# A change to a kernel

A Trainium2 kernel in raw Bass. Each change is traced through the code before it is run; then its result is given, and at the end why.

## The inputs

From the reference program:

~~~python
D_MODEL = 1024
BATCH = 1
SEQ = 256
DEPTH = 1
SSM_WIDTH = D_MODEL // 2
SSM_GROUP = 16
SSM_GROUPS = SSM_WIDTH // SSM_GROUP
SSM_STATE = 64
DT_MIN = 1e-3
DT_MAX = 1e-1
ATTN_HEADS = 8
HEAD_DIM = 64
ATTN_WIDTH = ATTN_HEADS * HEAD_DIM
MOBA_BLOCK = 256
MOBA_TOPK = 3
Q_CHUNK = 64
ROPE_THETA = 500000.0
ROT_DIM = HEAD_DIM // 4
IN_WIDTH = SSM_WIDTH + 3 * ATTN_WIDTH + 2 * D_MODEL
N_EXPERTS = 32
TOP_K = 4
D_FF = D_MODEL
SWIGLU_LIMIT = 7.0
SWIGLU_ALPHA = 1.702
EXPERT_ROWS = 256
RMS_EPS = 1e-5
kernel_name = 'hybrid_s5_moba_moe_block'
_drawn_inputs = setup_inputs
def setup_inputs(seed: int = 0) -> dict:
    key = jax.random.key(seed)
    ks = jax.random.split(key, 32)
    f32 = jnp.float32
    L, D, G, P, C = DEPTH, D_MODEL, SSM_GROUPS, SSM_STATE, SSM_GROUP
    def nrm(k, shape, scale):
        return jax.random.normal(k, shape, f32) * scale
    u01 = jax.random.uniform(ks[8], (L, G), f32)
    return {
        'x': nrm(ks[0], (BATCH, SEQ, D), 1.0),
        'c': nrm(ks[1], (BATCH, D), 1.0),
        'w_ada': nrm(ks[2], (L, D, 6 * D), D ** -0.5),
        'b_ada': nrm(ks[3], (L, 6 * D), 0.01),
        'g_mix': 1.0 + nrm(ks[4], (L, D), 0.01),
        'w_in': nrm(ks[5], (L, D, IN_WIDTH), D ** -0.5),
        'ssm_a_re': -0.5 + nrm(ks[6], (L, G, P), 0.01),
        'ssm_a_im': math.pi * jnp.arange(P, dtype=f32) + nrm(ks[7], (L, G, P), 0.01),
        'ssm_log_dt': math.log(DT_MIN) + u01 * (math.log(DT_MAX) - math.log(DT_MIN)),
        'ssm_b_re': nrm(ks[9], (L, G, P, C), (2 * C) ** -0.5),
        'ssm_b_im': nrm(ks[10], (L, G, P, C), (2 * C) ** -0.5),
        'ssm_c_re': nrm(ks[11], (L, G, C, P), (2 * P) ** -0.5),
        'ssm_c_im': nrm(ks[12], (L, G, C, P), (2 * P) ** -0.5),
        'ssm_d': nrm(ks[13], (L, SSM_WIDTH), 1.0),
        'w_glu': nrm(ks[14], (L, SSM_WIDTH, 2 * D), SSM_WIDTH ** -0.5),
        'w_attn_o': nrm(ks[15], (L, ATTN_WIDTH, D), ATTN_WIDTH ** -0.5),
        'w_out': nrm(ks[16], (L, D, D), D ** -0.5),
        'g_ffn': 1.0 + nrm(ks[17], (L, D), 0.01),
        'w_router': nrm(ks[18], (L, D, N_EXPERTS), D ** -0.5),
        'b_router': nrm(ks[19], (L, N_EXPERTS), 0.01),
        'w_gu': nrm(ks[20], (L, N_EXPERTS, D, 2 * D_FF), D ** -0.5),
        'b_gu': nrm(ks[21], (L, N_EXPERTS, 2 * D_FF), 0.01),
        'w_down': nrm(ks[22], (L, N_EXPERTS, D_FF, D), D_FF ** -0.5),
        'b_down': nrm(ks[23], (L, N_EXPERTS, D), 0.01),
        'g_final': 1.0 + nrm(ks[24], (D,), 0.01),
    }
def setup_inputs(seed=0):
    import zlib
    import numpy as np
    out = dict(_drawn_inputs(seed))
    spreads = {}
    factors = {'g_mix': 6.193,
     'ssm_a_re': 64.0,
     'ssm_log_dt': 20.947,
     'ssm_b_re': 22.472,
     'ssm_b_im': 32.195,
     'ssm_c_re': 25.152,
     'ssm_c_im': 22.018,
     'b_gu': 40.565,
     'b_down': 56.534,
     'g_final': 33.396,
     'ssm_a_im': 5.989,
     'g_ffn': 6.719,
     'b_router': 6.316}
    for name, (base, spread) in spreads.items():
        noise = np.random.default_rng([zlib.crc32(name.encode()), seed]).standard_normal(out[name].shape)
        drawn = base * np.exp(spread * noise) if base else spread * noise
        out[name] = jnp.asarray(drawn.astype(out[name].dtype))
    for name, factor in factors.items():
        out[name] = (out[name] * factor).astype(out[name].dtype)
    return out
~~~

## The kernel

This version passes the check below. Parts that the changes do not touch are left out, as marked.

~~~python
from contextlib import ExitStack
import numpy as np
import concourse.bass as bass
from concourse import mybir
F32 = mybir.dt.float32
I32 = mybir.dt.int32
ALU = mybir.AluOpType
ACT = mybir.ActivationFunctionType
AX = mybir.AxisListType
P = 128
D = 1024
T = 256
TT = T // P
KD = D // P
W = D // 2
KW = W // P
# ... lines 17 to 20 left out
CAP = 64
# ... lines 22 to 32 left out
C_ID, C_TRI, C_SLOT, C_TRI32, C_ID32, C_Q, C_E, C_MB, C_MC, C_SL = 0, 128, 256, 320, 352, 384, 400, 401, 403, 405
C_COS, C_SIN, C_ROT, C_CAUSAL = 408, 664, 920, 1048
C_ALL = 1432
BF16 = mybir.dt.bfloat16
R_C, R_GMIX, R_D, R_ADA, R_WIDE, R_GFFN, R_ALL = 0, 8, 16, 20, 36, 68, 76
WIDE_ROWS = (R_ALL - R_WIDE) // 2
SH1, SC1, GT1, SH2, SC2, GT2 = (8 * j for j in range(6))
def constants():
    c = np.zeros((P, C_ALL), np.float32)
    p = np.arange(P)
    c[:, C_ID:C_ID + P] = np.eye(P)
# ... lines 44 to 67 left out
def build(nc, x, c, w_ada, b_ada, g_mix, w_in, a_re, a_im, log_dt, b_re, b_im, c_re, c_im, ssm_d,
          w_glu, w_attn_o, w_out, g_ffn, w_router, b_router, w_gu, b_gu, w_down, b_down, g_final,
# ... lines 70 to 73 left out
    def sem(name):
        return ctx.enter_context(nc.semaphore(name))
    ring = sb("ring", [P, SLOTS, SLOT])
    x_tok = sb("x_tok", [P, TT, D])
    xn_tok = sb("xn_tok", [P, TT, D])
    hT = sb("hT", [P, KD, T])
    cst = sb("cst", [P, C_ALL])
    ones = sb("ones", [P, P])
    cols = sb("cols", [P, R_ALL])
# ... lines 83 to 88 left out
    ident = cst[:, C_ID:C_ID + P]
    zone = sb("zone", [P, 21504])
# ... lines 91 to 97 left out
    qT = cut(KW * T).rearrange("p (m t) -> p m t", m=KW)
    kT = cut(KW * T).rearrange("p (m t) -> p m t", m=KW)
    oT = cut(KW * T).rearrange("p (m t) -> p m t", m=KW)
    v_tok = cut(TT * W).rearrange("p (i n) -> p i n", i=TT)
    uT = cut(KW * T).rearrange("p (m t) -> p m t", m=KW)
# ... lines 103 to 105 left out
    BT = cut(2 * KW * P).rearrange("p (r m n) -> p r m n", r=2, m=KW)
    CT = cut(2 * KW * P).rearrange("p (r m n) -> p r m n", r=2, m=KW)
    gates = z.rearrange("p b r n -> p (b r n)")
    gate_mix, gate_ffn = gates[:, 0:D], gates[:, D:D + D // 2]
# ... lines 110 to 113 left out
    gluT = ecos.rearrange("p s t -> p (s t)")[:, 0:KW * T].rearrange("p (m t) -> p m t", m=KW)
    yaT = ecos.rearrange("p s t -> p (s t)")[:, 1024:3072].rearrange("p (m t) -> p m t", m=KD)
    sigb = ecos.rearrange("p s t -> p (s t)")[:, 3072:4096].rearrange("p (m t) -> p m t", m=KW)
# ... lines 117 to 134 left out
    def stored(k):
        return slice(P * (KW * (k % 2) + k // 2), P * (KW * (k % 2) + k // 2) + P)
# ... lines 137 to 140 left out
    rows = raw[0:R_WIDE, 3 * P:4 * P]
    wide_rows = raw[0:WIDE_ROWS, 4 * P:6 * P]
    b_in = kT.rearrange("p m t -> p (m t)")[:, 0:512].rearrange("p (r s c) -> p r s c", r=2, s=ST)
    c_in = oT.rearrange("p m t -> p (m t)")[:, 0:512].rearrange("p (r m n) -> p r m n", r=2, m=KW)
# ... lines 145 to 148 left out
    Cblk = blk[:, 1024:2048].rearrange("p (r m q n) -> p r m q n", r=2, m=KW, q=2)
# ... lines 150 to 165 left out
    wr2 = ptmp[:, 256:512].rearrange("p (k e) -> p k e", k=KD)
    gfin = xn_tok[:, 0, :]
    poswt, pickwT = xn_tok[:, 1, 0:2 * T], xn_tok[:, 1, 2 * T:3 * T]
    brow = cst[:, C_COS:C_COS + D]
    rowT = brow[3 * EXPERTS:P, 0:2 * T].rearrange("p (j t) -> p j t", j=2)
    wr = probs[:, 0:256].rearrange("p (k e) -> p k e", k=KD)
    rt = probs[:, 256:640].rearrange("p (j i e) -> p j i e", j=6, i=TT)
    lg = probs[:, 640:704].rearrange("p (i e) -> p i e", i=TT)
    brt = probs[:, 704:736]
    top = probs[:, 736:752].rearrange("p (i n) -> p i n", i=TT)
    rs = probs[:, 752:760].rearrange("p (i n) -> p i n", i=TT)
    chunk = probs[:, 760:768]
    hot = sb("hot", [P, 3, 48])
    posI = sb("posI", [P, TT, COLS])
    slotI = sb("slotI", [P, COLS])
    itab = sb("itab", [1, 48], I32)
    icnt = sb("icnt", [1, 2], I32)
    ps = ctx.enter_context(nc.psum_tensor("ps", [P, 8, 512], F32))
    arrived = [sem(f"arrived{s}") for s in range(SLOTS)]
# ... lines 185 to 190 stand in the diff
        probsT_up probsT_sb o_up o_sb mod2_sb row_up row_sb y_skip gelu sig_ga sig_gb sigb_set ya_set
        yb_used merged out_up x1 sq2 xn2 x2T_up h2_sb logit_up top_set ex_set sel_set pos_up pos_sb pos_half rT_up
        rT_sb extra_set cum_up hot_set item_up item_sb hotb_set pick_set hg_up hg_sb gated sig_set
        act_set y_sb pw_up pw_sb pwT_set actT_up actT_sb comb_up comb_add sq3 fin_out
        curve_set angle_set pick_half hg_half up_c gate_s xh_set xr_set xm_set rstd_set
        x_split scale1_set turn turned row_max sqsum2 lnD lnA lnP
        cond_half ada_used Bsum_set mask_set phase_hi scale2_set hgl_up hgl_sb sums_set""".split()
    S = {n: sem(n) for n in names}
    def linker(eng, s):
        count = [0]
        def link(ins):
            count[0] += 1
            ins.then_inc(s, 1)
            eng.wait_ge(s, count[0])
        return link
    def square(eng, link, n, own):
        a, b = ecos[:, own, n // 2:n // 2 + 1], esin[:, own, n // 2:n // 2 + 1]
        c1, s1 = ecos[:, own, n + 1:n + 2], esin[:, own, n + 1:n + 2]
        link(eng.tensor_tensor(c1, a, a, ALU.mult))
# ... lines 210 to 216 left out
            shape = [P, w, n - 1]
            cn, sn = (e[:, s:s + w, n:n + 1].to_broadcast(shape) for e in (ecos, esin))
            ct, st = ecos[:, s:s + w, 1:n], esin[:, s:s + w, 1:n]
            t0, t1 = (scratch[r][:, 0:w * (n - 1)].rearrange("p (s t) -> p s t", s=w) for r in range(2))
            link(eng.tensor_tensor(t0, ct, cn, ALU.mult))
            link(eng.tensor_tensor(t1, st, sn, ALU.mult))
            link(eng.tensor_tensor(ecos[:, s:s + w, n + 1:2 * n], t0, t1, ALU.subtract))
            link(eng.tensor_tensor(t0, ct, sn, ALU.mult))
            link(eng.tensor_tensor(t1, st, cn, ALU.mult))
            link(eng.tensor_tensor(esin[:, s:s + w, n + 1:2 * n], t0, t1, ALU.add))
    LOW, HIGH = slice(0, ST // 2), slice(ST // 2, ST)
    def first_phase(eng, link, own):
        link(eng.memset(ecos[:, own, 0:1], 1.0))
        link(eng.memset(esin[:, own, 0:1], 0.0))
        link(eng.tensor_copy(ecos[:, own, 1:2], sprm[:, 1, own].unsqueeze(2)))
        link(eng.tensor_copy(esin[:, own, 1:2], sprm[:, 2, own].unsqueeze(2)))
    def kp(w):
        return w.rearrange("(k p) n -> p k n", p=P)
    ada, win, glu, wao, wo = kp(w_ada[0]), kp(w_in[0]), kp(w_glu[0]), kp(w_attn_o[0]), kp(w_out[0])
# ... lines 236 to 244 stand in the diff
    use_order += several("ao", 0, 1) + several("glu", 0, 1, 2, 3) + several("out", 0, 1, 2, 3)
    done = {o: n + 1 for n, o in enumerate(use_order)}
    USED = len(use_order)
    def source(kind, n):
        if kind == "first":
            half, sc, k4 = n // 4, n % 4 // 2, n % 2
            return ada[:, 4 * k4:4 * k4 + 4, D * sc + W * half:D * sc + W * half + W]
        if kind == "ada":
            return ada[:, n % KD:n % KD + 1, 2 * D * (1 + n // KD):2 * D * (2 + n // KD)]
        if kind == "in":
            return win[:, 4 * (n % 2):4 * (n % 2) + 4, W * (n // 2):W * (n // 2) + W]
        if kind == "ao":
            return wao[:, :, W * n:W * n + W]
        if kind == "glu":
            j = (0, 2, 1, 3)[n]
            return glu[:, :, W * j:W * j + W]
        return wo[:, 2 * n:2 * n + 2, :]
    PROJ_BANK = (0, 2, 0, 2, 0, 0, 0, 4)
    ROT_BANK = (2, 0)
# ... lines 264 to 280 left out
    with nc.Block() as block:
        @block.sync
        def _(sp):
            sp.dma_start(rows[R_C:R_C + KD, :], c.rearrange("a (k p) -> (a k) p", p=P)).then_inc(S["rows_in"], 16)
            sp.dma_start(ident, const[:, C_ID:C_ID + P]).then_inc(S["rows_in"], 16)
            sp.dma_start(x_tok[:, :, :], x[0].rearrange("(i p) d -> p i d", p=P)).then_inc(S["x_in"], 16)
            def wait_free(n):
                if n >= SLOTS:
                    kind, number = order[n - SLOTS]
                    if kind == "ada":
# ... lines 291 to 293 left out
            def load_piece(n):
                kind, number = order[n]
# ... lines 296 to 298 left out
            def gu_rows(e):
                return w_gu[0, bass.ds(e, 1)].rearrange("e (a p b) n -> p (e a) b n", p=P, b=2)
            def dn_rows(e):
                return w_down[0, bass.ds(e, 1)].rearrange("e (h p q) n -> p (e h) q n", h=2, p=P)
            def load_gu(e, par, j):
                sp.dma_start(gu_slot(par, j), gu_rows(e)[:, j]).then_inc(gu_in[GU_PIECES * par + j], 16)
            def load_dn(e, j):
                sp.dma_start(dn_slot(j), dn_rows(e)[:, j]).then_inc(dn_in[j], 16)
            def half_gu(e, j, b):
                sp.dma_start(gu_slot(e, j)[:, b:b + 1, :], gu_rows(e)[:, j, b:b + 1]).then_inc(gu_in[GU_PIECES * e + j], 16)
            def half_dn(j, b):
                sp.dma_start(dn_slot(j)[:, 2 * b:2 * b + 2, :], dn_rows(0)[:, j, 2 * b:2 * b + 2]).then_inc(dn_in[j], 16)
            for n in range(place["in", 3] + 1):
                load_piece(n)
            sp.dma_start(cst[:, P:], const[:, P:]).then_inc(S["const_in"], 16)
            for r, (b, cc) in enumerate(((b_re, c_re), (b_im, c_im))):
                sp.dma_start(b_in[:, r], b[0].rearrange("(s q) p c -> (q p) s c", q=2)).then_inc(S["const_in"], 16)
                sp.dma_start(c_in[:, r], cc[0].rearrange("(m g) c p -> (g c) m p", m=KW)).then_inc(S["const_in"], 16)
            for n in range(place["in", 3] + 1, place["glu", 0]):
# ... lines 318 to 328 stand in the diff
            for n in range(place["out", 0], PRE):
                load_piece(n)
            for j in range(4):
                wait_free(PRE + j)
                half_gu(0, 2 + j // 2, j % 2)
            for j in range(4):
                wait_free(PRE + 4 + j)
                half_dn(j // 2, j % 2)
            sp.wait_ge(S["merged"], 2)
            half_gu(1, 0, 0), half_gu(1, 0, 1), half_gu(1, 1, 1)
            for j in range(4):
                wait_free(PRE + 8 + j)
                half_gu(1, 2 + j // 2, j % 2)
            half_gu(1, 1, 0)
            def next_gu(i, e, par):
                for j in range(GU_PIECES):
                    sp.wait_ge(w_used, i * PASS + (USED - 2 * PASS + j + 1))
                    load_gu(e, par, j)
            def next_dn(i, e):
# ... lines 348 to 359 left out
                next_gu(2 * q + 1, 2 * q + 1, 1)
            next_dn(EXPERTS - 1, EXPERTS - 1)
            sp.wait_ge(S["item_sb"], 5)
            count = sp.value_load(icnt[0:1, 0:1], min_val=EXPERTS, max_val=ITEMS)
            with sp.If(count > EXPERTS):
                with sp.Fori(EXPERTS // 2, (ITEMS + 1) // 2) as q:
                    for par in range(2):
                        with sp.If(2 * q + par < count):
                            e = sp.value_load(itab[0:1, bass.ds(2 * q + par, 1)], min_val=0, max_val=EXPERTS - 1)
                            next_gu(2 * q + par, e, par)
                            next_dn(2 * q + par, e)
            for i in range(TT):
                sp.wait_ge(S["fin_out"], i + 1)
                sp.dma_start(out[0, P * i:P * i + P, :], x_tok[:, i, :]).then_inc(S["out_stored"], 16)
            sp.wait_ge(S["out_stored"], 16 * TT)
        @block.tensor
        def _(pe):
            mm = nc.tensor.matmul
            def take(kind, number):
# ... lines 379 to 390 stand in the diff
                w = slot(take("first", a), 4)
                for kk in range(4):
                    k = 4 * k4 + kk
                    for j in range(4):
                        last = mm(ps[32 * j:32 * j + 32, 5 + half, P * sc:P * sc + P], condb[:, k, :], w[:, kk, P * j:P * j + P],
                                  start=(k == 0), stop=(k == KD - 1), skip_group_check=True)
                last.then_inc(w_used, 1)
            def first_columns(half):
                pe.wait_ge(S["modrow_sb"], half + 1)
                for cb in range(2):
                    last = nc.tensor.transpose(ps[:, 5 + half, P * cb:P * cb + P], first_row[half][:, P * cb:P * cb + P], ident)
                last.then_inc(S["modT_up"], 1)
            def x_columns(half):
                for k in range(4 * half, 4 * half + 4):
# ... lines 405 to 422 stand in the diff
                b = PROJ_BANK[g]
                if h == 0 and part[0] == 0:
                    if g == 0:
                        pe.wait_ge(S["sprm_sb"], 1)
                    elif g == 1:
                        pe.wait_ge(S["hD_sb"], 2)
                        pe.wait_ge(S["hA_sb"], 2)
                    elif g < 4:
                        pe.wait_ge(S["proj_sb"], g - 1)
                        if g == 3:
                            pe.wait_ge(S["rot_read"], 1)
                    elif g == 4:
                        pe.wait_ge(S["rot_read"], 2)
                    elif g < 7:
                        pe.wait_ge(S["proj_sb"], g)
                    else:
                        pe.wait_ge(S["scanned"], 8 * KW)
                for kk in part:
                    k = 4 * h + kk
# ... lines 442 to 452 left out
            def b_u(j):
                if j == 0:
                    pe.wait_ge(S["proj_sb"], 1)
                    pe.wait_ge(S["BT_sb"], 1)
                    pe.wait_ge(S["CT0_sb"], 1)
                else:
                    pe.wait_ge(S["scanned"], 4 * j)
                for r in range(2):
                    for q in range(2):
                        s = 2 * j + q
                        a = 32 * (s % 4)
                        last = mm(ps[:, 4 + q, T * r:T * r + T], BT[a:a + 32, r, s // 4, :], uT[a:a + 32, s // 4, :],
                                  start=True, stop=True, skip_group_check=True)
                last.then_inc(S["bu_up"], 1)
# ... lines 467 to 478 left out
            def b_columns():
                pe.wait_ge(S["mod1_sb"], 2)
                for r in range(2):
                    pe.wait_ge(S["Bblk_set"], 2 * r + 2)
                    for m in range(KW):
# ... lines 484 to 486 left out
            def c_columns(r):
# ... lines 488 to 490 left out
                for m in range(KW):
# ... lines 492 to 494 left out
            def rotate(src, n):
                pe.wait_ge(S["proj_sb"], 2 + n)
                pe.wait_ge(S["const_in"], 80)
                for m in range(KW):
                    last = mm(ps[:, ROT_BANK[n] + m // 2, (m % 2) * T:(m % 2) * T + T], cst[:, C_ROT:C_ROT + P], src[:, m, :],
# ... lines 500 to 534 left out
            proj(0, 0)
            first_products(4)
            for kk in range(3):
                proj(1, 0, (kk,))
                first_products(5 + kk)
            proj(1, 0, (3,))
            first_columns(1)
            proj(0, 1)
            proj(1, 1)
            proj(2, 0)
            b_columns()
            rotate(qT, 0)
            c_columns(0)
            c_columns(1)
            proj(2, 1, (0,))
            b_u(0)
            proj(2, 1, (1, 2, 3))
            proj(3, 0, (0,))
            rotate(kT, 1)
# ... lines 554 to 562 stand in the diff
                    b_u(2 * p + 3)
                proj(4 + p, 1, (0, 1))
                probs_columns(p)
                proj(4 + p, 1, (2, 3))
                weigh(p)
                if 2 * p + 4 < 8:
                    b_u(2 * p + 4)
            def modulation_products(n):
                pe.wait_ge(S["ada_used"], KD * n)
                pe.wait_ge(S["ones_set"], 1)
                for j in range(4):
                    last = mm(ps[32 * j:32 * j + 32, MOD_BANK[n], :], ones[:, 0:32], ada_sum[n][:, 512 * j:512 * j + 512],
                              start=True, stop=True, skip_group_check=True)
                last.then_inc(S["row_up"], 1)
            def modulation_columns(n):
                pe.wait_ge(S["modrow_sb"], 2 + n)
                for cb in range(4):
                    last = nc.tensor.transpose(ps[:, MOD_BANK[n], P * cb:P * cb + P], modrow.rearrange("p (a n b) -> p a b n", a=2, b=2)[:, cb // 2, cb % 2, :], ident)
                last.then_inc(S["modT_up"], 1)
            def gate_row(n):
                pe.wait_ge(S["mod2_sb"], n + 1)
                for k in range(KD):
                    t = (GT1, GT2)[n] + k
                    rows, bank = (slice(0, P), 6 + k // 4) if n == 0 else (slice(CAP * (k // 4), CAP * (k // 4) + CAP), 2)
                    own = ps[rows, bank, 2 * P * (k // 2 % 2):2 * P * (k // 2 % 2) + 2 * P].rearrange("p (n b) -> p b n", b=2)[:, k % 2]
                    last = mm(own, mod[:, t:t + 1].to_broadcast([P, rows.stop - rows.start]), ident, start=True, stop=True, skip_group_check=True)
                last.then_inc(S["row_up"], 1)
            for n in range(2):
                w = slot(take("ao", n), 4)
# ... lines 592 to 595 left out
                for kk in range(KW):
                    pe.wait_ge(S["o_sb"], kk + 1)
                    for m in range(4):
                        last = mm(ps[:, 2 * n + m // 2, (m % 2) * T:(m % 2) * T + T], w[:, kk, P * m:P * m + P], oT[:, kk, :],
                                  start=(kk == 0 and m % 2 == 0), stop=(kk == KW - 1), skip_group_check=True)
                last.then_inc(w_used, 1)
            pe.wait_ge(S["y_skip"], KW)
            modulation_products(1)
            pe.wait_ge(S["gelu"], 1)
            for n, b in enumerate((4, 6, 0, 2)):
                w = slot(take("glu", n), 4)
# ... lines 607 to 612 left out
                for kk in range(KW):
                    for m in range(4):
                        last = mm(ps[:, b + m // 2, (m % 2) * T:(m % 2) * T + T], w[:, kk, P * m:P * m + P], gluT[:, kk, :],
                                  start=(kk == 0 and m % 2 == 0), stop=(kk == KW - 1), skip_group_check=True)
# ... lines 617 to 647 left out
            tri = cst[:, C_TRI:C_TRI + P]
# ... lines 649 to 670 left out
            for h in range(2):
                for n in range(4):
# ... lines 673 to 690 left out
                    w = slot(place["out", n], 2)
# ... lines 692 to 737 left out
            def further_items():
# ... lines 739 to 746 left out
                for a in range(0, P, EXPERTS):
                    mm(ps[a:a + EXPERTS, 6, 1:2], cst[0:EXPERTS, C_TRI32:C_TRI32 + EXPERTS], chunk[0:EXPERTS, 3:4], start=True,
# ... lines 749 to 761 left out
                mm(ps[0:1, 6, 8:8 + ITEMS], cst[:, C_E:C_E + 1], hot[:, 0, 0:ITEMS], start=True, stop=True,
# ... lines 763 to 780 left out
            def item(i, par, turn, first=False):
# ... lines 782 to 787 left out
                for j in range(GU_PIECES):
# ... lines 789 to 794 left out
                    for kk in range(2):
                        for b in range(2):
                            for h in range(2):
                                last = mm(ps[CAP * h:CAP * h + CAP, b, :], hg[:, 2 * j + kk, :],
                                          w[:, kk, D * b + 512 * h:D * b + 512 * h + 512],
# ... lines 800 to 831 left out
                    for q in range(4):
                        if j == 0 and q % 2 == 0:
                            pe.wait_ge(S["actT_sb"], i * 2 + (q // 2 + 1))
                        for h in range(2):
                            last = mm(ps[CAP * h:CAP * h + CAP, 3, :], actT[:, q, j, :], w[:, q, 512 * h:512 * h + 512],
                                      start=False, stop=(j == DN_PIECES - 1 and q == 3), skip_group_check=True)
                    last.then_inc(w_used, 1)
            item(0, 0, 1, first=True)
            count = pe.value_load(icnt[0:1, 0:1], min_val=EXPERTS, max_val=ITEMS)
            with pe.Fori(0, EXPERTS // 2 - 1) as q:
                item(2 * q + 1, 1, q + 1)
                item(2 * q + 2, 0, q + 2)
            item(EXPERTS - 1, 1, EXPERTS // 2)
            with pe.If(count > EXPERTS):
                with pe.Fori(EXPERTS // 2, (ITEMS + 1) // 2) as q:
                    for par in range(2):
                        with pe.If(2 * q + par < count):
                            item(2 * q + par, par, q + 1)
            combine(count, 0), combine(count, 1)
# ... lines 851 to 865 stand in the diff
            nc.scalar.activation(ldt[:, :], ldt[:, :], ACT.Exp).then_inc(S["curve_set"], 1)
            act.wait_ge(S["angle_set"], 1)
            nc.scalar.activation(sprow[:, 0, :], sprow[:, 5, :], ACT.Exp).then_inc(S["curve_set"], 1)
            act.wait_ge(S["angle_set"], 2)
            nc.scalar.activation(sprow[:, 2, :], sprow[:, 6, :], ACT.Sin).then_inc(S["curve_set"], 1)
            nc.scalar.activation(sprow[:, 7, :], sprow[:, 6, :], ACT.Sin, scale=0.5).then_inc(S["curve_set"], 1)
            act.wait_ge(S["x_in"], 16)
            act.wait_ge(S["lnD"], 1)
            for i in range(TT):
                link(nc.scalar.activation(hT[:, 4 * i:4 * i + 4, :].rearrange("p k t -> p (k t)"), x_tok[:, i, :], ACT.Square,
                                          accum_out=stat[:, 0, i:i + 1]))
# ... lines 877 to 882 stand in the diff
                act.wait_ge(S["scale1_set"], half + 1)
                act.wait_ge(S["xT_up"], half + 1)
                for k in (4 * half + 2, 4 * half + 3):
                    nc.scalar.activation(hT[:, k, :], xT_bank(k), ACT.Identity,
                                         bias=mod[:, SH1 + k:SH1 + k + 1], scale=scale1[:, k:k + 1]).then_inc(S["hA_sb"], 1)
            first_row_copy(0)
            first_hidden(0)
            first_row_copy(1)
            first_hidden(1)
            def projected(g, dst):
                b = PROJ_BANK[g]
                act.wait_ge(w_used, done["in", 2 * g + 1])
                nc.scalar.copy(dst, ps[:, b:b + 2, :].rearrange("p b (m t) -> p (b m) t", t=dst.shape[2])).then_inc(S["proj_sb"], 1)
            def head_pair(p):
                act.wait_ge(S["negmax"], p + 1)
                for h in range(2):
                    for j, (a, b) in enumerate(((0, P), (P, 3 * P))):
                        c = 2 * j + h
                        nc.scalar.activation(prob[:, h, a:b], ps[:, 2 + h, a:b], ACT.Exp, bias=mx[:, p % 2, c:c + 1],
# ... lines 902 to 914 left out
            for r in range(2):
                for q in range(2):
                    nc.scalar.activation(Cblk[:, r, :, q, :], c_in[:, r], ACT.Copy,
                                         scale=cst[:, C_MC + q:C_MC + q + 1]).then_inc(S[f"Cblk{r}_set"], 1)
            for r in range(2):
                act.wait_ge(S["Bsum_set"], r + 1)
                for q in range(2):
                    nc.scalar.activation(Bblk[:, r, :, q, :], b_sum(r), ACT.Copy,
                                         scale=cst[:, C_MB + q:C_MB + q + 1]).then_inc(S["Bblk_set"], 1)
# ... lines 924 to 941 left out
            for j in range(2):
                act.dma_start(brow[EXPERTS * j:EXPERTS * j + EXPERTS, :], b_gu[0, :, D * j:D * j + D]).then_inc(S["late_in"], 16)
            act.dma_start(brow[2 * EXPERTS:3 * EXPERTS, :], b_down[0]).then_inc(S["late_in"], 16)
            act.wait_ge(S["y_skip"], KW)
# ... lines 946 to 954 left out
            def sigmoid_b(h):
                act.wait_ge(w_used, done["glu", 2 * h + 1])
# ... lines 957 to 969 left out
            nc.scalar.activation(stat[:, 1, 0:1], stat[:, 0, 0:1], ACT.Sqrt, bias=stat[:, 3, 0:1], scale=1.0 / D).then_inc(S["sq2"], 1)
# ... lines 971 to 981 left out
            nc.scalar.activation(mx[:, 0, 2:3], mx[:, 0, 0:1], ACT.Identity, bias=stat[:, 3, 0:1], scale=1.0 / D).then_inc(S["sqsum2"], 1)
# ... lines 983 to 989 left out
            nc.scalar.activation(stat[:, 1, 1:2], mx[:, 0, 1:2], ACT.Sqrt, bias=mx[:, 0, 2:3], scale=1.0 / D).then_inc(S["sq2"], 1)
# ... lines 991 to 1002 left out
            act.dma_start(gfin, g_final.rearrange("(a d) -> a d", a=1).to_broadcast([P, D])).then_inc(S["gfin_in"], 16)
# ... lines 1004 to 1027 left out
            for i in range(TT):
                act.wait_ge(S["comb_add"], count * 4 + (2 * i + 2))
                nc.scalar.activation(late[:, D * i:D * i + D], x_tok[:, i, :], ACT.Square,
                                     accum_out=stat[:, 0, i:i + 1]).then_inc(S["sqsum2"], 1)
                act.wait_ge(S["sqsum2"], 5 + i)
                nc.scalar.activation(stat[:, 1, i:i + 1], stat[:, 0, i:i + 1], ACT.Sqrt, bias=stat[:, 3, 0:1], scale=1.0 / D).then_inc(S["sq3"], 1)
        @block.gpsimd
        def _(pool):
# ... lines 1036 to 1049 left out
            nc.gpsimd.tensor_copy(maskb, cst[:, C_CAUSAL:C_CAUSAL + P]).then_inc(S["mask_set"], 1)
# ... lines 1051 to 1054 left out
                xr, xi = xs[:, b, 0, :].rearrange("p (s t) -> p s t", s=2), xs[:, b, 1, :].rearrange("p (s t) -> p s t", s=2)
                t = ptmp[:, :].rearrange("p (s t) -> p s t", s=2)
                pool.wait_ge(S["scanned"], 4 * j + 4)
                if j == 0:
                    pool.wait_ge(S["phases"], 1)
                if j >= 2:
                    pool.wait_ge(S["xs_read"], j // 2)
                link(nc.gpsimd.tensor_tensor(xr, zr, cs, ALU.mult))
                link(nc.gpsimd.tensor_tensor(t, zi, sn, ALU.mult))
                link(nc.gpsimd.tensor_tensor(xr, xr, t, ALU.subtract))
                link(nc.gpsimd.tensor_tensor(xi, zr, sn, ALU.mult))
                link(nc.gpsimd.tensor_tensor(t, zi, cs, ALU.mult))
                nc.gpsimd.tensor_tensor(xi, xi, t, ALU.add).then_inc(S["xs_set"], 1)
                pool.wait_ge(S["xs_set"], j + 1)
        @block.vector
        def _(dve):
            link = linker(dve, S["lnD"])
            V = nc.vector
            link(V.memset(stat[:, 3, :], EPS))
# ... lines 1074 to 1080 stand in the diff
            V.tensor_copy(condb[:, :, :], cond[:, :].unsqueeze(2).to_broadcast([P, KD, 32])).then_inc(S["cond_set"], 1)
            dve.wait_ge(S["curve_set"], 1)
            dve.wait_ge(S["ssm_in"], 48)
            dtb = ldt[:, :].unsqueeze(2).to_broadcast([ST, 2, N])
            def mod_group(ap, n):
                return ap[:, 2 * KD * n:2 * KD * (n + 1)].rearrange("p (j c) -> p c j", j=4)
            def modT(bank):
                return ps[:, bank, :].rearrange("p (c j r) -> p c j r", c=4, j=4)[:, :, :, 0]
            def first_part(ap, half):
                return ap[:, 0:2 * KD].rearrange("p (s h j) -> p s h j", s=2, h=2)[:, :, half, :]
            def firstT(half):
                return ps[:, 5 + half, 0:T].rearrange("p (s j r) -> p s j r", s=2, j=4)[:, :, :, 0]
            def row(j):
                return sprow[:, j, :]
            def two(ap):
                return ap.rearrange("s (q n) -> s q n", q=2)
            V.tensor_tensor(two(row(5)), two(are[:, :]), dtb, ALU.mult).then_inc(S["angle_set"], 1)
            link(V.tensor_tensor(two(row(6)), two(aim[:, :]), dtb, ALU.mult))
            link(V.tensor_scalar(row(8), row(6), 1.0 / TWO_PI, ROUND, ALU.mult, ALU.add))
# ... lines 1100 to 1103 left out
                rest -= parts[-1]
            for part in parts + [rest]:
                link(V.scalar_tensor_tensor(row(6), row(8), -float(part), row(6), ALU.mult, ALU.add))
            V.tensor_scalar(row(6), row(6), float(np.float32(3.1415925)), -float(np.float32(3.1415925)), ALU.min, ALU.max).then_inc(S["angle_set"], 1)
            dve.wait_ge(S["curve_set"], 4)
            link(V.tensor_tensor(row(1), row(7), row(7), ALU.mult))
            link(V.tensor_scalar(row(1), row(1), -2.0, 1.0, ALU.mult, ALU.add))
            link(V.tensor_tensor(row(8), row(0), row(1), ALU.mult))
            link(V.tensor_tensor(row(9), row(0), row(2), ALU.mult))
            link(V.tensor_scalar(row(8), row(8), -1.0, None, ALU.add))
            link(V.tensor_tensor(row(10), are[:, :], are[:, :], ALU.mult))
            link(V.tensor_tensor(row(11), aim[:, :], aim[:, :], ALU.mult))
            link(V.tensor_tensor(row(10), row(10), row(11), ALU.add))
            link(V.reciprocal(row(10), row(10)))
            dve.wait_ge(S["sq1"], 1)
            link(V.reciprocal(stat[:, 2, :], stat[:, 1, :]))
            for i in range(TT):
                V.tensor_scalar(xn_tok[:, i, :], x_tok[:, i, :], stat[:, 2, i:i + 1], None, ALU.mult).then_inc(S["xn1"], 1)
            link(V.tensor_tensor(row(11), row(8), are[:, :], ALU.mult))
# ... lines 1123 to 1128 stand in the diff
            V.tensor_tensor(row(4), row(11), row(10), ALU.mult).then_inc(S["ssm_rows"], 1)
            dve.wait_ge(S["sprm_up"], 1)
            V.tensor_copy(sprm[:, :, :].rearrange("p j s -> p (j s)"), ps[:, 0, P:P + 5 * ST]).then_inc(S["sprm_sb"], 1)
            dve.wait_ge(S["sprm_sb"], 1)
            def first_modulation(half):
                dve.wait_ge(S["modT_up"], half + 1)
                V.tensor_tensor(first_part(mod, half), firstT(half), first_part(cols[:, R_ADA:R_ADA + 2 * KD], half),
                                ALU.add).then_inc(S["mod1_sb"], 1)
                dve.wait_ge(S["mod1_sb"], half + 1)
                k4 = slice(4 * half, 4 * half + 4)
                V.scalar_tensor_tensor(scale1[:, k4], mod[:, SC1 + 4 * half:SC1 + 4 * half + 4], 1.0,
                                       cols[:, R_GMIX + 4 * half:R_GMIX + 4 * half + 4], ALU.add, ALU.mult).then_inc(S["scale1_set"], 1)
                dve.wait_ge(S["scale1_set"], half + 1)
                dve.wait_ge(S["xT_up"], half + 1)
                for k in (4 * half, 4 * half + 1):
                    V.tensor_scalar(hT[:, k, :], xT_bank(k), scale1[:, k:k + 1],
                                    mod[:, SH1 + k:SH1 + k + 1], ALU.mult, ALU.add).then_inc(S["hD_sb"], 1)
# ... lines 1146 to 1154 stand in the diff
            level(T // 4)
            dve.wait_ge(S["const_in"], 80)
            cr = sprm[:, 3, :].unsqueeze(2).to_broadcast([P, ST, C])
            ci = sprm[:, 4, :].unsqueeze(2).to_broadcast([P, ST, C])
            t0, t1 = (tmp[:, j, T:2 * T].rearrange("p (s c) -> p s c", s=ST) for j in range(2))
            for r in range(2):
                link(V.tensor_tensor(t0, b_in[:, r], cr, ALU.mult))
                link(V.tensor_tensor(t1, b_in[:, 1 - r], ci, ALU.mult))
                V.tensor_tensor(b_sum(r), t0, t1, ALU.subtract if r == 0 else ALU.add).then_inc(S["Bsum_set"], 1)
                dve.wait_ge(S["Bsum_set"], r + 1)
            level(T // 2)
            V.engine_nop().then_inc(S["phases"], 1)
            def rotary(n):
                dst = (qT, kT)[n]
                cos, sin = (cst[:, c:c + T].unsqueeze(1).to_broadcast([P, 2, T]) for c in (C_COS, C_SIN))
                dve.wait_ge(S["rot_up"], n + 1)
                for b in range(2):
                    t = tmp[:, b, :].rearrange("p (m t) -> p m t", m=2)
                    own = dst[:, 2 * b:2 * b + 2, :]
# ... lines 1174 to 1224 left out
            def skip(m):
                dve.wait_ge(S["xs_read"], m + 1)
                V.scalar_tensor_tensor(uT[:, m, :], uT[:, m, :], cols[:, R_D + m:R_D + m + 1],
                                       ps[:, 6, (m % 2) * T:(m % 2) * T + T], ALU.mult, ALU.add).then_inc(S["y_skip"], 1)
            def modulation(n):
                dve.wait_ge(S["modT_up"], n + 2)
                V.tensor_tensor(mod_group(mod, n), modT(MOD_BANK[n]), mod_group(cols[:, R_ADA:R_ADA + 6 * KD], n),
                                ALU.add).then_inc(S["mod2_sb"], 1)
                dve.wait_ge(S["mod2_sb"], n)
                if n == 2:
                    V.scalar_tensor_tensor(scale2[:, :], mod[:, SC2:SC2 + KD], 1.0, cols[:, R_GFFN:R_GFFN + KD], ALU.add, ALU.mult).then_inc(S["scale2_set"], 1)
                    dve.wait_ge(S["scale2_set"], 1)
            def ada_part(a):
                k, n = a % KD, 1 + a // KD
                at = place["ada", a]
                dve.wait_ge(arrived[at % SLOTS], 16 * (at // SLOTS + 1))
                if a == 0:
                    dve.wait_ge(S["xs_set"], 2 * KW)
# ... lines 1243 to 1263 left out
            def attended(h):
                dve.wait_ge(S["sig_gb"], 1)
                dve.wait_ge(w_used, done["ao", h])
# ... lines 1267 to 1296 left out
            V.tensor_copy(hot[:, 0, 0:EXPERTS], cst[:, C_ID32:C_ID32 + EXPERTS]).then_inc(S["pos_sb"], 1)
# ... lines 1298 to 1326 left out
            slots = cst[:, C_SLOT:C_SLOT + CAP]
# ... lines 1328 to 1332 left out
            add_rows_of(0, 0, D, ps[:, 4:6, :].rearrange("p b n -> p (b n)"))
# ... lines 1334 to 1360 left out
            def first_modulated(half):
# ... lines 1362 to 1367 left out
                else:
                    dve.wait_ge(S["turn"], 4 * 2 * KW + 1)
# ... lines 1370 to 1405 left out
            iq = cst[:, C_Q:C_Q + OVER]
# ... lines 1407 to 1414 left out
            V.tensor_copy(slotI[:, 0:EXPERTS], cst[:, C_SL:C_SL + 1].to_broadcast([P, EXPERTS])).then_inc(S["item_sb"], 1)
            V.tensor_scalar(slotI[:, EXPERTS:ITEMS], ps[:, 5, 0:OVER], -1.0, cst[:, C_SL:C_SL + 1], ALU.mult, ALU.add).then_inc(S["item_sb"], 1)
# ... lines 1417 to 1472 left out
_INS = ["x", "c", "w_ada", "b_ada", "g_mix", "w_in", "ssm_a_re", "ssm_a_im", "ssm_log_dt", "ssm_b_re", "ssm_b_im",
        "ssm_c_re", "ssm_c_im", "ssm_d", "w_glu", "w_attn_o", "w_out", "g_ffn", "w_router", "b_router", "w_gu", "b_gu",
        "w_down", "b_down", "g_final"]
def kernel(**inputs):
# ... lines 1477 to 1482 left out
    out = nc.dram_tensor("out_0", (1, T, D), F32, kind="ExternalOutput").ap()
# ... lines 1484 to 1486 left out
~~~

## The check

Each version is built for the chip and then run in the instruction-level simulator with its race detector on. The run must end, and the outputs must be finite and agree with the reference within bounds. A version can fail by a data race, a semaphore race, a deadlock, NaN or inf, wrong values, a read of memory that it has not written, or a refusal by the build. The simulator fills memory that was never written with NaN and refuses most reads of bytes that still belong to an earlier tile.

## Change 1, to the kernel above

~~~diff
--- before.py
+++ after.py
@@ -185,6 +185,7 @@
     gu_in = [sem(f"gu_in{s}") for s in range(2 * 4)]
     dn_in = [sem(f"dn_in{s}") for s in range(2)]
     w_used = sem("w_used")
+    more_rows_in, more_cols_up = sem("more_rows_in"), sem("more_cols_up")
     names = """x_in const_in rows_in ssm_in late_in gfin_in out_stored ones_set cols_up cols_sb cond_set ssm_rows sprm_up sprm_sb Bblk_set Cblk0_set
         Cblk1_set BT_up CT0_up CT1_up BT_sb CT0_sb CT1_sb phases modrow_sb modT_up mod1_sb sq1 xn1 xT_up
         hD_sb hA_sb proj_sb bu_up scanned xs_set xs_read rot_up rot_read rope_set sc_up negmax expd probs
@@ -236,9 +237,8 @@
     def several(kind, *numbers):
         return [(kind, n) for n in numbers]
     order = several("first", 0, 1, 2, 3) + several("in", 0, 2) + several("first", 4, 5, 6, 7) + several("in", 1, *range(3, 15))
-    order += several("ada", 0, 1, 2) + several("in", 15) + several("ada", 3, 4, 5) + several("ao", 0) + several("ada", 6, 7)
-    order += several("ao", 1) + several("ada", 8, 9, 10) + several("glu", 0) + several("ada", 11, 12) + several("glu", 1)
-    order += several("ada", 13, 14, 15) + several("glu", 2, 3) + several("out", 0, 1, 2, 3)
+    order += several("ada", 0, 1, 2) + several("in", 15) + several("ada", 3, 4, 5) + several("ao", 0, 1) + several("ada", 6, 7)
+    order += several("glu", 0, 1) + several("ada", 8, 9, 10) + several("glu", 2, 3) + several("ada", *range(11, 16)) + several("out", 0, 1, 2, 3)
     place = {o: n for n, o in enumerate(order)}
     PRE = len(order)
     use_order = several("first", 0, 1, 2, 3) + several("in", 0) + several("first", 4, 5, 6, 7) + several("in", 2, 1, *range(3, 16))
@@ -318,11 +318,11 @@
                 load_piece(n)
             sp.wait_ge(S["sc_up"], HEADS // 2)
             half_gu(0, 0, 0)
-            for n in range(place["glu", 0], place["glu", 0] + 2):
+            for n in range(place["glu", 0], place["ada", 8]):
                 load_piece(n)
             sp.wait_ge(S["xs_read"], KW)
             half_gu(0, 1, 0), half_gu(0, 1, 1)
-            for n in range(place["glu", 0] + 2, place["out", 0]):
+            for n in range(place["ada", 8], place["out", 0]):
                 load_piece(n)
             sp.wait_ge(w_used, done["ao", 1])
             half_gu(0, 0, 1)
@@ -379,12 +379,8 @@
                 n = place[kind, number]
                 pe.wait_ge(arrived[n % SLOTS], 16 * (n // SLOTS + 1))
                 return n
-            pe.wait_ge(S["rows_in"], 112)
-            nc.tensor.transpose(ps[:, 0, 0:R_WIDE], rows[:, :], cst[0:R_WIDE, C_ID:C_ID + R_WIDE])
-            for b in range(2):
-                last = nc.tensor.transpose(ps[:, 0, R_WIDE:R_ALL].rearrange("p (v b) -> p b v", b=2)[:, b],
-                                           wide_rows.rearrange("v (n b) -> v b n", b=2)[:, b], cst[0:WIDE_ROWS, C_ID:C_ID + WIDE_ROWS])
-            last.then_inc(S["cols_up"], 1)
+            pe.wait_ge(S["rows_in"], 32)
+            nc.tensor.transpose(ps[:, 1, 0:KD], rows[0:KD, :], cst[0:KD, C_ID:C_ID + KD]).then_inc(S["cols_up"], 1)
             pe.wait_ge(S["cond_set"], 1)
             def first_products(a):
                 half, sc, k4 = a // 4, a % 4 // 2, a % 2
@@ -405,18 +401,24 @@
                     for i in range(TT):
                         last = nc.tensor.transpose(xT_bank(k)[:, P * i:P * i + P], xn_tok[:, i, P * k:P * k + P], ident)
                 last.then_inc(S["xT_up"], 1)
-            for a in range(2):
+            first_products(0)
+            pe.wait_ge(more_rows_in, 80)
+            nc.tensor.transpose(ps[:, 0, 0:R_WIDE], rows[:, :], cst[0:R_WIDE, C_ID:C_ID + R_WIDE])
+            for b in range(2):
+                last = nc.tensor.transpose(ps[:, 0, R_WIDE:R_ALL].rearrange("p (v b) -> p b v", b=2)[:, b],
+                                           wide_rows.rearrange("v (n b) -> v b n", b=2)[:, b], cst[0:WIDE_ROWS, C_ID:C_ID + WIDE_ROWS])
+            last.then_inc(more_cols_up, 1)
+            for a in range(1, 3):
                 first_products(a)
             pe.wait_ge(S["xn1"], TT)
             x_columns(0)
-            first_products(2)
-            x_columns(1)
+            first_products(3)
             pe.wait_ge(S["ssm_rows"], 1)
             for j in range(5):
                 last = nc.tensor.transpose(ps[:, 0, P + ST * j:P + ST * j + ST], sprow[:, j, :], cst[0:ST, C_ID:C_ID + ST])
             last.then_inc(S["sprm_up"], 1)
-            first_products(3)
             first_columns(0)
+            x_columns(1)
             def proj(g, h, part=(0, 1, 2, 3)):
                 n = take("in", 2 * g + h)
                 w = slot(n, 4)
@@ -554,9 +556,10 @@
             proj(3, 0, (1, 2, 3))
             b_u(1)
             proj(3, 1)
-            b_u(2)
             for p in range(HEADS // 2):
                 scores(p)
+                if p == 0:
+                    b_u(2)
                 proj(4 + p, 0)
                 c_x(p)
                 if 2 * p + 3 < 8:
@@ -851,15 +854,15 @@
         @block.scalar
         def _(act):
             link = linker(act, S["lnA"])
-            ada_bias = b_ada.rearrange("a n -> (a n)")
-            act.dma_start(rows[R_ADA:R_ADA + 2 * KD, :], ada_bias[0:2 * D].rearrange("(k p) -> k p", p=P)).then_inc(S["rows_in"], 16)
-            act.dma_start(wide_rows[0:4 * KW, :], ada_bias[2 * D:6 * D].rearrange("(k p) -> k p", p=2 * P)).then_inc(S["rows_in"], 16)
-            act.dma_start(rows[R_GMIX:R_GMIX + KD, :], g_mix.rearrange("a (k p) -> (a k) p", p=P)).then_inc(S["rows_in"], 16)
-            act.dma_start(wide_rows[4 * KW:5 * KW, :], g_ffn.rearrange("a (k p) -> (a k) p", p=2 * P)).then_inc(S["rows_in"], 16)
-            act.dma_start(rows[R_D:R_D + KW, :], ssm_d.rearrange("a (k p) -> (a k) p", p=P)).then_inc(S["rows_in"], 16)
             act.dma_start(are[:, :], a_re[0].rearrange("(s q) p -> s (q p)", q=2)).then_inc(S["ssm_in"], 16)
             act.dma_start(aim[:, :], a_im[0].rearrange("(s q) p -> s (q p)", q=2)).then_inc(S["ssm_in"], 16)
             act.dma_start(ldt[:, :], log_dt.rearrange("a (s q) -> (a s) q", q=2)).then_inc(S["ssm_in"], 16)
+            ada_bias = b_ada.rearrange("a n -> (a n)")
+            act.dma_start(rows[R_ADA:R_ADA + 2 * KD, :], ada_bias[0:2 * D].rearrange("(k p) -> k p", p=P)).then_inc(more_rows_in, 16)
+            act.dma_start(wide_rows[0:4 * KW, :], ada_bias[2 * D:6 * D].rearrange("(k p) -> k p", p=2 * P)).then_inc(more_rows_in, 16)
+            act.dma_start(rows[R_GMIX:R_GMIX + KD, :], g_mix.rearrange("a (k p) -> (a k) p", p=P)).then_inc(more_rows_in, 16)
+            act.dma_start(wide_rows[4 * KW:5 * KW, :], g_ffn.rearrange("a (k p) -> (a k) p", p=2 * P)).then_inc(more_rows_in, 16)
+            act.dma_start(rows[R_D:R_D + KW, :], ssm_d.rearrange("a (k p) -> (a k) p", p=P)).then_inc(more_rows_in, 16)
             act.wait_ge(S["cols_sb"], 1)
             nc.scalar.activation(cond[:, :], cols[:, R_C:R_C + KD], ACT.Sigmoid).then_inc(S["cond_half"], 1)
             act.wait_ge(S["ssm_in"], 48)
@@ -877,6 +880,7 @@
             nc.scalar.activation(stat[:, 1, :], stat[:, 0, :], ACT.Sqrt, bias=stat[:, 3, 0:1], scale=1.0 / D).then_inc(S["sq1"], 1)
             def first_row_copy(half):
                 act.wait_ge(w_used, done["first", 4 * half + 3])
+                act.wait_ge(S["ssm_rows"], 1)
                 nc.scalar.copy(first_row[half], ps[:, 5 + half, 0:T]).then_inc(S["modrow_sb"], 1)
             def first_hidden(half):
                 act.wait_ge(S["mod1_sb"], half + 1)
@@ -1074,7 +1078,7 @@
             for table in (hot, posI):
                 link(V.memset(table[:, :, :], 0.0))
             dve.wait_ge(S["cols_up"], 1)
-            V.tensor_copy(cols[:, :], ps[:, 0, 0:R_ALL]).then_inc(S["cols_sb"], 1)
+            V.tensor_copy(cols[:, R_C:R_C + KD], ps[:, 1, 0:KD]).then_inc(S["cols_sb"], 1)
             dve.wait_ge(S["cols_sb"], 1)
             dve.wait_ge(S["cond_half"], 1)
             link(V.tensor_tensor(cond[:, :], cond[:, :], cols[:, R_C:R_C + KD], ALU.mult))
@@ -1123,6 +1127,8 @@
             link(V.tensor_tensor(row(12), row(9), aim[:, :], ALU.mult))
             link(V.tensor_tensor(row(11), row(11), row(12), ALU.add))
             link(V.tensor_tensor(row(3), row(11), row(10), ALU.mult))
+            dve.wait_ge(more_cols_up, 1)
+            V.tensor_copy(cols[:, KD:R_ALL], ps[:, 0, KD:R_ALL]).then_inc(S["cols_sb"], 1)
             link(V.tensor_tensor(row(11), row(9), are[:, :], ALU.mult))
             link(V.tensor_tensor(row(12), row(8), aim[:, :], ALU.mult))
             link(V.tensor_tensor(row(11), row(11), row(12), ALU.subtract))
@@ -1146,9 +1152,10 @@
             def level(n):
                 square(V, link, n, LOW)
                 double(V, link, n, LOW, (tmp[:, 0], tmp[:, 1]) if n < T // 2 else (ptmp, probs))
+            dve.wait_ge(S["cols_sb"], 2)
+            first_modulation(0)
             first_phase(V, link, LOW)
             level(2)
-            first_modulation(0)
             for n in (4, 8, 16, 32):
                 level(n)
             first_modulation(1)
~~~

### Trace

1. The hunks, in order.
 - Semaphores: `more_rows_in` and `more_cols_up` are added.
 - `order`: the late pieces `ao`, `glu` and `ada` 6 to 15 are permuted; ring slots follow `place`.
 - Sync queue: the two split points of the late loads become `place["ada", 8]`.
 - PE start: `rows_in` wait 112 becomes 32; only `rows[0:KD]` is transposed, into bank 1.
 - PE products: the other row transposes (bank 0) go after `first_products(0)`; `x_columns(1)` goes after `first_columns(0)`; `first_products(3)` goes before the `ssm_rows` wait.
 - PE scan: `b_u(2)` (banks 4, 5) goes after `scores(0)`.
 - ACT DMAs: `ssm_in` loads first; five row loads now count on `more_rows_in`.
 - ACT `first_row_copy`: a wait on `ssm_rows` is added.
 - DVE: the `cols` copy is split in two; `first_modulation(0)` goes before `first_phase`, after a wait for `cols_sb` 2.

2. DMA counts. `rows_in` now receives 16 from `c` and 16 from `ident`, both on the sync queue, and the wait is 32. `more_rows_in` receives five times 16 and the wait is 80. Both waits ask for the full total. The Trainium skill's page on DMA states that an intermediate value says nothing about which bytes landed; neither wait is intermediate. The first transpose reads `rows[0:8]` (the `c` rows) and `cst[0:8, 0:8]`, both under `rows_in`. The later ones read all 36 `rows`, `wide_rows` (16 + 4 = 20 partitions, WIDE_ROWS = 40/2 = 20) and the identity, all under 32 and 80. Every byte has landed before its read.

3. Operands. The new transpose takes [8, 128] with an 8 by 8 identity into `ps[:, 1, 0:8]`, FP32, one bank. `cols[:, 0:8]` is copied from there. The second copy takes `ps[:, 0, 8:76]`; bank 0 received 0:36 and 36:76, so all 68 columns exist. `cols` is written by halves 0:8 and 8:76 with no gap. `R_GMIX` is 8, so nothing beyond `R_C` is needed by the first copy. ACT's `cond` activation reads `cols[:, R_C:R_C + KD]` after `cols_sb` 1. Legal and complete.

4. Could bank 1 still be read when PE writes there again? PE waits `cond_set` immediately afterwards. DVE issues `cond_set` after waiting for `cols_sb` 1, the completion of the bank 1 read. The next PE writes come after, so this closes.

5. Could bank 0 collide? PE writes the row transposes and raises `more_cols_up`; DVE waits for it and copies. The next PE write to bank 0 is the `sprow` transposes, after `ssm_rows` 1. DVE raises `ssm_rows` on `row(4)`, issued after the copy and after three linked operations; the skill's PSUM page describes the VectorE queue as strict FIFO and its VectorE page says the next operation starts only when the pipe empties. So the copy has ended. PE writes to banks 5 and the `xT` banks meanwhile are in other banks than 0, provided `xT_bank` is not in bank 0; `proj(0, 0)` overwrites banks 0 and 1 after only `sprm_sb` in the printed waits, which speaks against that for the half still unread.

6. Could the new wait on `more_cols_up` deadlock DVE? It needs PE past `first_products(0)`, which needs `cond_set` (raised by DVE much earlier) and the first piece. PE's own next waits are `xn1`, raised by DVE before this wait, and `ssm_rows`, raised after it. PE reaches `more_cols_up` without either. No cycle.

7. `first_products(3)` now precedes the `ssm_rows` wait, so `done["first", 3]` no longer implies `ssm_rows`. Does the ACT write to `first_row` overlap something DVE still reads? The definition of `first_row` is left out; the added `act.wait_ge(S["ssm_rows"], 1)` restores the ordering with DVE's reads of `are`, `aim` and scratch rows. It does not restore the ordering after PE's read of `sprow` rows 0 to 4, which matters only if `first_row` lies in `sprow`; that is not visible. The row transposes precede `first_products(1)` in PE order, so `rows` and `wide_rows` are read before `done["first", 3]`.

8. PE now waits in `first_columns(0)` for `modrow_sb` 1 before `x_columns(1)`. ACT gives it after `w_used` and `ssm_rows`, with `sq1` behind it; none needs `xT_up` 2. DVE's `first_modulation(0)` needs `modT_up` 1 and `xT_up` 1, from `first_columns(0)` and `x_columns(0)`. `first_modulation(1)` needs `xT_up` 2, and `modT_up` 2 from `first_columns(1)`, which lies after `proj(0, 0)`, which needs only half 0 of `hT`. No cycle.

9. `x_columns(1)` now writes PSUM while DVE and ACT may read half 0 of `xT` and DVE may read `firstT(0)` in bank 5. Do the halves share a bank? `xT_bank` is left out. `proj(1, 0)` writes banks 2 and 3 after `hD_sb` 2 and `hA_sb` 2, exactly half 0's reads, and before `first_columns(1)` lets half 1 be read. So half 1 is outside banks 2 and 3, and by `proj(0, 0)` outside 0 and 1. Bank 5 holds row products and bank 6 those of half 1. Four 256-column tiles fill banks 4 and 7, which fits; half 0 fits banks 2 and 3, as its waits suggest. No collision is shown.

10. `cols_sb` reaches 2 by two DVE increments in order; the ACT wait at 1 needs only the first. `first_modulation(0)` reads `cols[:, R_ADA...]` and `R_GMIX` after waiting for 2. No other engine increments it. The `link` count on `lnD` still follows program order, as `first_modulation` uses none.

11. Ring order. Positions now: `ao` 30, 31; `ada` 6, 7 at 32, 33; `glu` 0, 1 at 34, 35; `ada` 8 to 10 at 36 to 38; `glu` 2, 3 at 39, 40; `ada` 11 to 15 at 41 to 45; `out` 46 to 49. The total of 50 and `place["out", 0]` are unchanged, so PRE and the slots of the expert halves stand. The load ranges end at 34, 36, 46 and 50 without gap or repeat. `wait_free` looks up the displaced piece by kind.

12. Could the later loading of `ada` 8 deadlock? It now follows the sync wait `xs_read` KW. `xs_read` needs `c_x(3)` on PE, which needs `in` pieces up to 14, already loaded, and attention work by DVE for earlier heads. `ada_part(0)` waits for `xs_set` 8, so the scan never depends on it. `modulation_products(1)` needs only `ada_used` 8, meaning `ada` 0 to 7, at 33 or below. The DVE places of `ada_part(8)` onward are left out, as is SLOTS; no printed line closes a cycle.

13. `b_u(2)` after `scores(0)`: it waits for `scanned` 8 and writes banks 4 and 5, where scores go to banks 2 and 3 (`ps[:, 2 + h, ...]`). A hang would need DVE to take scan 2 before the rotation of `kT`, whose product is issued before `b_u(1)`. That DVE order is left out; `bu_up` still counts in the order j = 0, 1, 2.

14. No fault follows from the printed lines. The riskiest new access is `x_columns(1)` beside the reads of half 0, closed as far as shown by the halves lying in different banks; next is `first_row` after the shifted products, closed by the `ssm_rows` wait. The remaining risk is a hang through hidden DVE order. The forecast is a pass.

Verdict before the run: it passes the check (chance of passing: 78 in 100).

### Result

The version passed the check. It also gave the right result on a Trainium2 chip.

## Why change 1 passed

A near version failed with a data race:

~~~text
RaceCondition: Single-core race (core 0)
WRITE(zone) without proper synchronization with prior op READ(zone) which is DVE instruction #34, but this WRITE is only synchronized with DVE instructions through #26.
Prior Instruction I-3176 : DVE TensorTensor wait:S[lnD]>=26 out=[dt.float32@zone_set+14720:[[21504, 16], [1, 128]]] in=[dt.float32@zone_set+14720:[[21504, 16], [1, 128]], dt.float32@zone_set+14848:[[21504, 16], [1, 128]]] op=AluOpType.subtract  update:S[lnD]++1
Current Instruction I-2560 : ACT TensorCopy wait:S[w_used]>=4 out=[dt.float32@zone_set+14848:[[21504, 128], [1, 256]]] in=[dt.float32@ps_set+2560:[[4096, 128], [1, 256]]]  update:S[modrow_sb]++1
~~~

From that version to this one:

~~~diff
--- before.py
+++ after.py
@@ -881,4 +881,5 @@
             def first_row_copy(half):
                 act.wait_ge(w_used, done["first", 4 * half + 3])
+                act.wait_ge(S["ssm_rows"], 1)
                 nc.scalar.copy(first_row[half], ps[:, 5 + half, 0:T]).then_inc(S["modrow_sb"], 1)
             def first_hidden(half):
~~~

The place likeliest to break is ACT's copy into `first_row`. The change moves `first_products(3)` ahead of PE's `pe.wait_ge(S["ssm_rows"], 1)`. The copy's wait, `act.wait_ge(w_used, done["first", 4 * half + 3])`, is 4 for half 0. It no longer implies that DVE has finished its `sprow` arithmetic. In the old order PE passed that wait before the fourth product.

The near version's message shows the result. ACT writes 256 columns of `zone` from 14848 after only `w_used` 4. DVE instruction #34 still reads 14848 and writes 14720. Its in-place subtract matches `link(V.tensor_tensor(row(11), row(11), row(12), ALU.subtract))`, so `first_row[0]` likely starts on `row(12)`. The write was ordered only through DVE #26, likely by way of `xn1`.

The one differing line, `act.wait_ge(S["ssm_rows"], 1)`, closes this. DVE raises `ssm_rows` on the `row(4)` multiply. That comes after the linked subtract has completed, because `link` waits on its count.

The deciding rule, from the message, is that a write must be synchronized with earlier reads of its bytes. The code supplies the wait. The new wait adds no cycle, since DVE reaches `ssm_rows` after `more_cols_up`, which PE raises without needing `modrow_sb`.

The trace in hindsight. Step 7 decided it: it saw that `done["first", 3]` no longer implies `ssm_rows` and that the added wait restores the order.

Step 5 is false in "the next operation starts only when the pipe empties": the VectorE page adds that a next op that is not held starts earlier, and that the DRAIN makes no read-after-write safe. The links after the copy still wait for later completions.

Step 7's doubt about `sprow` rows 0 to 4 is settled for half 0: with `row(11)` at 14720 and a step of 128, those rows span 13312 to 13951, below 14848. Half 1's place is not printed.

Steps 9, 12 and 13 rested partly on left-out lines (`xT_bank`, DVE order). The pass reports no fault there in the simulator.

To carry over. When a tensor-engine product moves ahead of a semaphore wait, check which consumers of that product's counter had relied on the wait to protect shared scratch, and whether each now waits on that semaphore itself.
